# A change to a kernel

A Trainium2 kernel in raw Bass. Each change is traced through the code before it is run; then its result is given, and at the end why.

## The inputs

From the reference program:

~~~python
D_MODEL = 1024
BATCH = 1
SEQ = 512
DEPTH = 2
DEC_BATCH = 8
DEC_SEQ = 8
PAST_LEN = 1024
PAGE_SIZE = 128
N_EVEN = (DEPTH + 1) // 2
N_ODD = DEPTH // 2
ATT_HEADS = 8
HEAD_DIM = 64
ATT_WIDTH = ATT_HEADS * HEAD_DIM
MOBA_BLOCK = 256
MOBA_TOPK = 3
Q_BLOCK = 128
LRU_WIDTH = 512
LRU_BLOCKS = 8
LRU_BLOCK_DIM = LRU_WIDTH // LRU_BLOCKS
LRU_C = 8.0
CONV_W = 4
EVEN_IN = 3 * ATT_WIDTH + 2 * LRU_WIDTH
EVEN_MIX = ATT_WIDTH + LRU_WIDTH
SSD_INNER = 2 * D_MODEL
SSD_HEAD_DIM = 64
SSD_HEADS = SSD_INNER // SSD_HEAD_DIM
SSD_GROUPS = 8
SSD_HPG = SSD_HEADS // SSD_GROUPS
SSD_STATE = 128
SSD_CHUNK = 128
SSD_CONV_DIM = SSD_INNER + 2 * SSD_GROUPS * SSD_STATE
SSD_IN = SSD_INNER + SSD_CONV_DIM + SSD_HEADS
D_FF = 2816
N_EXPERTS = 8
TOP_K = 2
D_FF_EXPERT = 1408
DN_ALPHA = (2 * DEPTH) ** 0.25
DN_BETA = (8 * DEPTH) ** -0.25
LN_EPS = 1e-5
RMS_EPS = 1e-6
kernel_name = 'moba_rglru_ssd_hybrid_step'
F32 = jnp.float32
~~~

The reference program's inputs, by name, type and shape:

~~~text
x_prompt: float32 [1, 512, 1024]
x_sample: float32 [8, 8, 1024]
cache_k: float32 [1, 80, 128, 8, 64]
cache_v: float32 [1, 80, 128, 8, 64]
page_table: int32 [8, 8]
state_lru_h: float32 [1, 8, 512]
state_lru_conv: float32 [1, 8, 3, 512]
state_ssm: float32 [1, 8, 32, 64, 128]
state_ssd_conv: float32 [1, 8, 3, 4096]
w_in_even: float32 [1, 1024, 2560]
lru_conv_w: float32 [1, 4, 512]
lru_conv_b: float32 [1, 512]
lru_w_a: float32 [1, 8, 64, 64]
lru_b_a: float32 [1, 8, 64]
lru_w_x: float32 [1, 8, 64, 64]
lru_b_x: float32 [1, 8, 64]
lru_lambda: float32 [1, 8, 64]
w_out_even: float32 [1, 1024, 1024]
ssd_w_in: float32 [1, 1024, 6176]
ssd_conv_w: float32 [1, 4, 4096]
ssd_conv_b: float32 [1, 4096]
ssd_dt_bias: float32 [1, 32]
ssd_a_log: float32 [1, 32]
ssd_d: float32 [1, 32]
ssd_norm_g: float32 [1, 2048]
ssd_w_out: float32 [1, 2048, 1024]
ffn_w1: float32 [1, 1024, 2816]
ffn_w3: float32 [1, 1024, 2816]
ffn_w2: float32 [1, 2816, 1024]
moe_router: float32 [1, 1024, 8]
moe_w1: float32 [1, 8, 1024, 1408]
moe_w3: float32 [1, 8, 1024, 1408]
moe_w2: float32 [1, 8, 1408, 1024]
ln_mix_g: float32 [2, 1024]
ln_mix_b: float32 [2, 1024]
ln_ffn_g: float32 [2, 1024]
ln_ffn_b: float32 [2, 1024]
~~~

## The kernel

This version passes the check below. Parts that the changes do not touch are left out, as marked.

~~~python
from contextlib import ExitStack
import numpy as np
import concourse.bass as bass
from concourse import mybir
F32 = mybir.dt.float32
F32R = mybir.dt.float32r
I32 = mybir.dt.int32
ALU = mybir.AluOpType
ACT = mybir.ActivationFunctionType
AX = mybir.AxisListType.X
ds = bass.ds
P = 128
D = 1024
KD = D // P
SEQ, DEC_B, DEC_T = 512, 8, 8
NS = DEC_B * DEC_T
T = SEQ + NS
HALF = T // 2
# ... lines 19 to 30 left out
FF = 2816
SG, SH, SN = 8, 32, 128
XT, BC = 2048 // P, 8
XBC = XT + 2 * BC
SCONV = XBC * P
SIN = 2048 + SCONV + SH
NE, FE, FET = 8, 1408, 1408 // P
ALPHA = float(4 ** 0.25)
LN_EPS, RMS_EPS = 1e-5, 1e-6
NEG = -1e30
SLOTS = 4
KMAX = 11
CW = 2 * P
RAW = 3
# ... lines 45 to 51 left out
C_XBC = C_L2 + KD // 2
C_DT = C_XBC + XBC // 2
C_Z = C_DT + 1
C_L6 = C_Z + XT // 2
C_MOE = C_L6 + KD
PER_E = FET + KD // 2
NSLOT = 6
# ... lines 59 to 62 left out
FROUNDS = FF // FE
# ... lines 64 to 67 left out
        self.eng, self.sem, self.n, self.turn = eng, sem, 0, 0
# ... lines 69 to 79 left out
        self.sem, self.at = sem, {n: i + 1 for i, n in enumerate(names)}
    def __getitem__(self, name):
        return self.at[name]
def build(nc, I, O):
    ctx = ExitStack()
    with ctx:
        def sb(name, shape, dt=F32):
            return ctx.enter_context(nc.sbuf_tensor(name, shape, dt))
        def sem(name):
            return ctx.enter_context(nc.semaphore(name))
        ring = sb("ring", [P, SLOTS, KMAX, CW])
        ring_base = nc.sbuf_base - 4 * SLOTS * KMAX * CW
        xT = sb("xT", [P, KD, T])
# ... lines 93 to 100 left out
        ones = sb("ones", [P, P])
# ... lines 102 to 115 left out
        eps = sb("eps", [P, 2])
        pages = sb("pages", [1, DEC_B * NPAGES], I32)
        stat = sb("stat", [P, 160])
        before = sb("before", [P, P])
# ... lines 120 to 127 left out
        ps = ctx.enter_context(nc.psum_tensor("ps", [P, 8, 512], F32))
        def at(off, *dims):
            n = int(np.prod(dims))
            assert off + n <= ARENA, (off, dims, ARENA)
            v = arena[:, off:off + n]
            if len(dims) == 2:
                return v.rearrange("p (a b) -> p a b", a=dims[0])
            if len(dims) == 3:
                return v.rearrange("p (a b c) -> p a b c", a=dims[0], b=dims[1])
            return v
# ... lines 138 to 168 left out
        w_l2 = at(18688, KD, D)
# ... lines 170 to 174 left out
        qa = [spare(t, 2560, DEC_B // 2, 2, 32) for t in range(AT)]
        xf_h, xf_l = split_at("xf_h", 0, KD, T), split_at("xf_l", 4608, KD, T)
# ... lines 177 to 183 stand in the diff
        acc = at(27648 + 4 * PADT, 2, PADT)
        x_raw = [spare(0, 2048 * n, KD, CW) for n in range(2)]
        SLOT = KMAX * CW
        in_dt = split_spare("in_dt", C_DT % SLOTS, 0, KD, CW)
        xw_h = [split_spare("xw_h0", 0, 4096, KD, P), split_spare("xw_h1", 3, 0, KD, P)]
        xw_l = [split_spare("xw_l0", 3, 1024, KD, P), in_dt[:, :, P:CW]]
        assert C_DT % SLOTS == 2 and 4096 + KD * P <= 2 * SLOT
# ... lines 191 to 194 left out
        dec_m = e_flat[0:NS, 0:256].rearrange("p (h t b) -> p h t b", h=2, t=XT)
# ... lines 196 to 226 left out
        def slot_views(n, where, off, base):
            raw = where[:, off:off + 2048]
            lo = nc.alloc_sbuf_tensor_at(f"blk_lo{n}", [P, 2048], F32R, offset=base + 4 * off)
            hi = nc.alloc_sbuf_tensor_at(f"blk_hi{n}", [P, 2048], F32R, offset=base + 4 * (off + 2048))
# ... lines 231 to 265 left out
        ln_g = [par[:, 1, 48:56], par[:, 1, 80:88], par[:, 1, 56:64], par[:, 1, 88:96]]
        ln_b = [par[:, 1, 64:72], par[:, 1, 96:104], par[:, 1, 72:80], par[:, 1, 104:112]]
# ... lines 268 to 271 left out
        loaded = [sem(f"loaded{s}") for s in range(SLOTS)]
        moe_loaded = [sem(f"moe_loaded{s}") for s in range(RAW)]
        used = sem("used")
# ... lines 275 to 281 left out
        stages = ["l1", "l2", "xb", "z", "l6"]
        first = dict(l1=C_L1, l2=C_L2, xb=C_XBC, dt=C_DT, z=C_Z, l6=C_L6)
        per_unit = dict(l6=2)
        def done(stage, n):
            return SLOTS + first[stage] + per_unit.get(stage, 1) * (n + 1)
# ... lines 287 to 294 stand in the diff
        tp_mm, tp_up, out_mm, out_up = [sem(n) for n in ("tp_mm", "tp_up", "out_mm", "out_up")]
        v_in, v_in_last = [sem(f"v_in{n}") for n in range(2)], [sem(f"v_in_last{n}") for n in range(2)]
# ... lines 297 to 313 left out
        w_hi, w_lo, w_used = sem("w_hi"), sem("w_lo"), sem("w_used")
# ... lines 315 to 336 left out
        def z_bank(t):
            return (0, 2, 6)[t % 3]
        def l2_bank(d):
            b = (0, 4, 6, 2)[d % 4]
            return ps[:, b:b + 2, 0:HALF]
# ... lines 342 to 383 left out
        def _(sp):
# ... lines 385 to 491 left out
            sp.wait_ge(ss_out, 16 * XT)
            sp.wait_ge(y_ok, XT)
            w6 = I["ssd_w_out"][0]
            for m in range(1, NZ + KD):
                j, h = (m - NZ) // 2, (m - NZ) % 2
                if m >= 2:
                    sp.wait_ge(w_lo, LO0 + z_last(m - 2) + 1)
                for dst, src in (pair(w, 0, KD, m * CW) if m < NZ else pair(w6, 8 * h, 8, j * CW))(z_raw[m % 2]):
                    sp.dma_start(dst, src).then_inc(loaded[(C_Z + m) % SLOTS], 16)
            def moe_block(r, e, b):
# ... lines 502 to 506 left out
                else:
# ... lines 508 to 510 left out
                    sp.dma_start(raw[:, 0:m * D].rearrange("p (f n) -> p f n", f=m), w[:, f:f + m, :]).then_inc(here, 16)
# ... lines 512 to 517 stand in the diff
            st = sp.dma_start
            st(O["ssd_conv_prompt"][0, 0], tail_s[0:HIST, :]).then_inc(tl_out, 16)
# ... lines 520 to 525 left out
            st(ln_row_g, I["ln_ffn_g"][1:2, :].broadcast_to([P, D])).then_inc(in_par, 16)
            st(ln_row_b, I["ln_ffn_b"][1:2, :].broadcast_to([P, D])).then_inc(in_par, 16)
# ... lines 528 to 557 left out
        def _(pool):
# ... lines 559 to 618 left out
            pool.wait_ge(free["l1"], 8)
# ... lines 620 to 634 left out
            for t_, pn, sn, out in ((k_tok, "k_prompt", "k_sample", k_out), (v_tok, "v_prompt", "v_sample", v_out)):
                pool.wait_ge(kvt_up, 4 if out is k_out else 8)
                pool.wait_ge(kvt_up_a, 4 if out is k_out else 8)
                st(O[pn][0, 0].rearrange("(c p) h d -> p c (h d)", p=P), t_[:, 0:NCH, :]).then_inc(out, 16)
                st(O[sn][0].rearrange("b t h d -> (b t) (h d)"), t_[0:NS, NCH, :]).then_inc(out, 16)
            for s in range(NA):
# ... lines 641 to 643 left out
                for hh in range(2):
                    rc = stat[:, 144 + 2 * (s % 2) + hh:145 + 2 * (s % 2) + hh]
                    pool.tensor_tensor(pp[s % 2][hh][:, 0:w], pp[s % 2][hh][:, 0:w], rc.broadcast_to([P, w]), ALU.mult).then_inc(pn_ok, 1)
                if s + 4 < NA:
# ... lines 648 to 654 stand in the diff
            def by_sequence(g):
                pool.wait_ge(pre_up, 4 * g + PRE_UP["small"])
# ... lines 657 to 702 left out
            pool.wait_ge(ss_out, 16 * XT)
# ... lines 704 to 707 left out
        def _(pe):
            mmul, tr = pe.matmul, pe.transpose
            pe.sem_inc(used, SLOTS)
            def unit(stage, n, bank, parts, X, M=P):
                pe.wait_ge(free[stage], n + 1)
# ... lines 713 to 715 left out
                for s, v, _, _, _ in parts:
                    pe.wait_ge(s, v)
                tiles = 1 if M < P else 2
                for q, (_, _, slot, k0, nk) in enumerate(parts):
                    for j in range(tiles):
                        for k in range(nk):
                            for h in range(2):
                                last = mmul(ps[0:M, bank + 2 * j + h, 0:HALF], slot[:, k, j * P:j * P + M],
                                            X[:, k0 + k, HALF * h:HALF * (h + 1)],
                                            start=(k0 + k == 0), stop=(k0 + k == total - 1))
# ... lines 726 to 748 stand in the diff
                    pe.wait_ge(xt_up, u - 3)
                for q in range(4):
                    if u < 8:
                        last = tr(ps[0:27, 4 + u % 4, q * P:(q + 1) * P], ssd_tail[:, 4 * u + q, :], ident[:])
                    else:
                        last = tr(ps[0:36, 4 + u % 4, q * P:(q + 1) * P], lru_tail[:, q, :], ident[:])
                last.then_inc(xt_mm, 1)
# ... lines 756 to 776 left out
            pe.wait_ge(free["l1"], 2 + L1_GATES)
# ... lines 778 to 909 left out
            for s in range(NA + 5):
# ... lines 911 to 942 left out
                if pr is not None:
# ... lines 944 to 947 left out
                        l2_half(2, range(4, 8), True, False)
            pe.wait_ge(out_up, len(OUTS))
# ... lines 950 to 958 stand in the diff
                if n >= 2:
                    pe.wait_ge(f_bank, n - 1)
# ... lines 961 to 977 stand in the diff
            mmul(ps[:, 7, 0:5 * SH], ones[0:1, :], dt_row[:].rearrange("p c h -> p (c h)"), start=True, stop=False, skip_group_check=True)
            for k in range(KD):
                pe.wait_ge(ln_out, KD + k + 1)
                for c, (m, c0) in enumerate(CHUNKS):
                    for r in ((0,) if m == P else (0, NS)):
                        last = mmul(ps[r:r + m, 7, c * SH:(c + 1) * SH], xT[:, k, c0:c0 + m], ring[:, C_DT % SLOTS, k, 0:SH],
                                    start=False, stop=(k == KD - 1), skip_group_check=True)
            last.then_inc(pe_step.sem, 1)
            def xb_unit(n, j):
                pe.wait_ge(free["xb"], n + 1)
                if j == 1:
                    pe.wait_ge(dve_step.sem, dve_step["dt_a"])
                for q in range(2):
                    pe.wait_ge(w_lo, 2 * RAW + TILES * FROUNDS + 2 * n + q + 1)
                    for part_, (w, a) in enumerate(((xw_h[q], xs_h), (xw_l[q], xs_h), (xw_h[q], xs_l))):
                        for k in range(KD):
                            if j == 0 and q == 0 and part_ == 0:
                                pe.wait_ge(x_lo, KD + k + 1)
# ... lines 996 to 998 left out
                    last.then_inc(w_used if q == 0 else used, 1)
# ... lines 1000 to 1002 left out
            pe.wait_ge(free["xb"], XU - SLOTS + 1)
# ... lines 1004 to 1132 left out
            pe.wait_ge(y_ok, XT)
            pe.wait_ge(ss_ok, 2 * XT)
# ... lines 1135 to 1142 left out
            def z_products(i, bank, first, final, ready):
                for part_, w in enumerate((wz_h, wz_l, wz_h)):
                    if part_ < 2:
                        pe.wait_ge(w_lo if part_ else w_hi, (LO0 if part_ else HI0) + i + 1)
                    for k in range(KD):
                        x = ready(part_ == 2, k)
                        for h in range(2):
                            last = mmul(ps[:, bank + h, 0:HALF], w[i % 3][:, k, :], x[:, HALF * h:HALF * (h + 1)],
                                        start=(first and part_ == 0 and k == 0), stop=(final and part_ == 2 and k == KD - 1))
                last.then_inc(w_used, 1)
            for i in range(XT):
                def ready(low, k):
                    if i == 0:
                        pe.wait_ge(x_lo if low else x_hi, (2 * KD if low else 0) + k + 1)
                    return (xz_l if low else xz_h)[:, k, :]
                if i >= 3:
                    pe.wait_ge(free["z"], i - 2)
                z_products(i, z_bank(i), True, True, ready)
                if i >= 2 and i % 2 == 0:
                    z_sums(i // 2 - 1)
# ... lines 1163 to 1170 stand in the diff
                            pe.wait_ge(yl_ok if low else yh_ok, 4 * h + k // 2 + 1)
                        return (y_l if low else y_h)[:, 8 * h + k, :]
# ... lines 1173 to 1178 stand in the diff
                pe.wait_ge(ln_out, 2 * KD + k + 1)
                for h in range(2):
                    last = mmul(ps[0:NE, h, 0:HALF], router[:, k, :], xT[:, k, HALF * h:HALF * (h + 1)], start=(k == 0), stop=(k == KD - 1))
            last.then_inc(pe_step.sem, 1)
            def token_rows(n):
                m, c0 = CHUNKS[n // 2]
                pe.wait_ge(xt_up, 9 + n - 3 if n >= 4 else 6 + n)
                for k in range(4):
                    last = tr(ps[0:m, 4 + n % 4, k * P:(k + 1) * P], xT[:, 4 * (n % 2) + k, c0:c0 + m], ident[:])
# ... lines 1188 to 1221 left out
            def up_tile(r, f):
                pe.wait_ge(up_free, FET * r + f + 1)
                for j in range(2):
# ... lines 1225 to 1230 left out
                    _, wh, wl = blk[b % NSLOT]
# ... lines 1232 to 1239 left out
            def down_tile(r, f):
# ... lines 1241 to 1244 left out
                _, wh, wl = blk[b % NSLOT]
# ... lines 1246 to 1279 left out
            for c, (m, c0) in enumerate(CHUNKS):
                if c >= 2:
                    pe.wait_ge(end_dve, END_DVE[f"row{c - 2}"])
                for g in range(2):
                    for q, (u, y) in enumerate(((0, yl_h), (0, yl_l), (1, yl_h), (1, yl_l))):
                        if c == 0:
                            s_ = dve_step if y is yl_l else act_step
                            pe.wait_ge(s_.sem, s_[f"y{'l' if y is yl_l else 'h'}{2 * g + u}"])
# ... lines 1288 to 1290 left out
        def _(act):
# ... lines 1292 to 1307 left out
            ld(shist_in[0:DEC_B * HIST, :], I["state_ssd_conv"][0].rearrange("b t d -> (b t) d")).then_inc(in_par, 16)
            def banks(b):
# ... lines 1310 to 1333 stand in the diff
                    f(tail_s[0:27, u * 512:(u + 1) * 512], ps[0:27, 4 + u % 4, :], ACT.Copy).then_inc(xt_up, 1)
                else:
                    f(tail_l[0:36, :], ps[0:36, 4 + u % 4, :], ACT.Copy).then_inc(xt_up, 1)
# ... lines 1337 to 1339 left out
            def l1(n):
                act.wait_ge(used, done("l1", n))
                f(halves(proj[:, 2 * L1_ORDER[n] + 1, :]), banks(L1_BANK[n] + 2), ACT.Copy).then_inc(free_act1, 1)
# ... lines 1343 to 1345 left out
            f(stat[:, 8:12], stat[:, 4:8], ACT.Exp, scale=-1.0).then_inc(act_step.sem, 1)
            act.wait_ge(dve_step.sem, dve_step["lam_u"])
            f(stat[:, 16:20], stat[:, 12:16], ACT.Ln).then_inc(act_step.sem, 1)
            for n in range(4, L1_GATES):
                l1(n)
            for t in range(LT):
                act.wait_ge(gr_mm, t + 1)
                f(halves(lru_a[:, t * T:(t + 1) * T]), banks(2 * t), ACT.Sigmoid, bias=b_gate[0][:, t:t + 1]).then_inc(gr_ok, 1)
            for t in range(LT):
                act.wait_ge(gi_mm, t + 1)
                f(halves(lru_i[:, t * T:(t + 1) * T]), banks(2 * t), ACT.Sigmoid, bias=b_gate[1][:, t:t + 1]).then_inc(gi_ok, 1)
# ... lines 1357 to 1361 left out
            f(lru_t[:], lru_t[:], ACT.Sqrt).then_inc(act_step.sem, 1)
            def tokens(n):
                act.wait_ge(kvt_tr, n + 1)
                dst = (k_tok if n < 4 else v_tok)
                f(dst[0:NS, NCH, (n % 4) * P:(n % 4 + 1) * P], ps[0:NS, TOK_BANK[n] + 1, 0:P], ACT.Copy).then_inc(kvt_up_a, 1)
# ... lines 1367 to 1413 left out
            def heads_out(pr):
                act.wait_ge(out_mm, OUTS["pv_s", pr] + 1)
                f(o_s[:].rearrange("p b n -> p (b n)"), ps[:, 3, 0:2 * P], ACT.Copy).then_inc(out_up, 1)
            for s in range(NA + 5):
# ... lines 1418 to 1436 left out
                if pr is not None:
# ... lines 1438 to 1440 left out
            act.sem_inc(w_used, RAW)
            def f_round(n):
                u, m = n % TILES, n // 2
                K = KD if u // 2 < FET else FET
                if n % 2 == 0:
# ... lines 1446 to 1455 stand in the diff
                        f_round(u)
                if n % PER_E < FET:
                    act.wait_ge(w_used, RAW + 2 * n + 2)
# ... lines 1459 to 1464 stand in the diff
                    act.wait_ge(loaded[c % SLOTS], 32 * (c // SLOTS + 1 + (c % SLOTS == C_DT % SLOTS)))
                    act.wait_ge(w_used, RAW + TILES * FROUNDS + n)
# ... lines 1467 to 1476 stand in the diff
                act.wait_ge(used, done("xb", n))
                act.wait_ge(cv_y, n + 1)
                b, s = 4 * (j % 2), 2 * (j % 2)
                f(raw[:, s:s + 2, HIST:HIST + HALF], ps[:, b:b + 4:2, 0:HALF], ACT.Copy)
                f(raw[:, s:s + 2, HIST + HALF:HIST + SEQ], ps[:, b + 1:b + 4:2, 0:SEQ - HALF], ACT.Copy)
                for q in range(2):
                    smp = raw[:, s + q, HIST + SEQ:].rearrange("p (b t) -> p b t", t=HIST + DEC_T)
                    last = f(smp[:, :, HIST:], ps[:, b + 1 + 2 * q, SEQ - HALF:HALF].rearrange("p (b t) -> p b t", t=DEC_T), ACT.Copy)
                last.then_inc(free["xb"], 1)
# ... lines 1486 to 1558 left out
            def z_round(i):
# ... lines 1560 to 1563 left out
                f(wz_h[i % 3][:], z_raw[m % 2][:, 0:KD, q * P:(q + 1) * P], ACT.Copy).then_inc(w_hi, 1)
            def z_root(n):
# ... lines 1566 to 1568 left out
                f(halves(z_r), banks(4), ACT.Sqrt, bias=eps[:, 1:2], scale=1.0 / (2 * P)).then_inc(z_rt, 1)
            def y_high(n):
                act.wait_ge(z_ok, n + 1)
                f(y_h[:, 2 * n:2 * n + 2, :], xbc[:, 2 * n:2 * n + 2, :], ACT.Copy).then_inc(yh_ok, 1)
            act.wait_ge(y_ok, XT)
            act.wait_ge(ss_ok, 2 * XT)
            z_round(0)
            for k in range(KD):
                f(xz_h[:, k, :], xT[:, k, :], ACT.Copy).then_inc(x_hi, 1)
            z_round(1)
            act.wait_ge(ss_out, 16 * XT)
            z_round(2)
            for i in range(XT):
                act.wait_ge(w_used, USED0 + i + 1)
                if i >= 2:
                    act.wait_ge(z_gate, i - 1)
                f(halves(z_s[:, i % 2, :]), banks(z_bank(i)), ACT.Silu).then_inc(free["z"], 1)
                z_round(i + 3)
                if i % 2:
# ... lines 1588 to 1593 left out
                    f(z_q[:], xbc[:, 2 * n:2 * n + 2, :], ACT.Square).then_inc(z_sqd, 1)
            y_high(NZ - 2)
            z_root(NZ - 1)
# ... lines 1597 to 1603 stand in the diff
                raw, hi, _ = blk[b % NSLOT]
                act.wait_ge(blk_in[b % NSLOT], 16 * (3 * r + b // NSLOT + 1))
                f(hi[:, 0:width(b)], raw[:, 0:width(b)], ACT.Copy).then_inc(blk_hi, 1)
            def sorted_hi(r):
                act.wait_ge(xg_tr, r + 1)
                for s in range(4):
                    f(xgs[:, 2 * s:2 * s + 2, 0, :], ps[:, s, 0:2 * CAP].rearrange("p (k n) -> p k n", k=2), ACT.Copy).then_inc(xs_hi, 1)
            for n in range(10):
                m = CHUNKS[n // 2][0]
                act.wait_ge(xt_mm, 9 + n + 1)
                f(xt[0:m, n // 2, 512 * (n % 2):512 * (n % 2) + 512], ps[0:m, 4 + n % 4, :], ACT.Copy).then_inc(xt_up, 1)
# ... lines 1615 to 1625 left out
            def hidden_hi(r, v):
                act.wait_ge(hm_ok, FET * r + v + 1)
                f(hs[:, 2 * CAP * v:2 * CAP * v + CAP], e_m[:, v % 2, :], ACT.Copy).then_inc(hh_ok, 1)
            def up_round(r):
                for v in range(FET):
                    act.wait_ge(up_mm, 2 * FET * r + 2 * v + 2)
                    act.wait_ge(up_free, FET * r + v + 2)
                    f(e_l[:], ps[:, 2 * (v % 2):2 * (v % 2) + 2, CAP:2 * CAP], ACT.Copy).then_inc(lc_ok, 1)
# ... lines 1634 to 1662 left out
            for g in range(2):
                for u in range(2):
                    f(yl_h[:, u, 512 * g:512 * g + 512], ps[:, 4 + 2 * u + g, :], ACT.Copy).then_inc(act_step.sem, 1)
            sm, nm, vs, sd = [stat[:, 8 * n:8 * n + 5] for n in range(4)]
            def row_sum(c):
                m = CHUNKS[c][0]
                act.wait_ge(end_dve, END_DVE[f"row{c}"])
                f(junk[c % 2][0:m], xt[0:m, c, :], ACT.Identity, accum_out=sm[0:m, c:c + 1]).then_inc(end_act, 1)
            def row_std(c):
                m = CHUNKS[c][0]
                act.wait_ge(end_dve, END_DVE[f"mean{c}"])
                f(junk[2][0:m], xt[0:m, c, :], ACT.Square, bias=nm[0:m, c:c + 1], accum_out=vs[0:m, c:c + 1]).then_inc(end_act, 1)
                act.wait_ge(end_act, END_ACT[f"std{c}"] - 1)
                f(sd[0:m, c:c + 1], vs[0:m, c:c + 1], ACT.Sqrt, bias=eps[0:m, 0:1], scale=1.0 / D).then_inc(end_act, 1)
# ... lines 1677 to 1682 left out
        def _(dve):
            link = Chain(dve, dve_c)
            tt, tsc, stt, cp = dve.tensor_tensor, dve.tensor_scalar, dve.scalar_tensor_tensor, dve.tensor_copy
            def banks(b):
# ... lines 1687 to 1708 stand in the diff
                cp(xT[:, k, 0:SEQ], ps[:, b, :])
                cp(xT[:, k, SEQ:T], ps[:, b + 1, 0:NS]).then_inc(x_up, 1)
# ... lines 1711 to 1720 left out
            dve.sem_inc(free["l1"], 2)
            def l1(n):
                dve.wait_ge(used, done("l1", n))
                cp(halves(proj[:, 2 * L1_ORDER[n], :]), banks(L1_BANK[n])).then_inc(free["l1"], 1)
# ... lines 1725 to 1727 left out
            dve.wait_ge(free["l1"], 4)
# ... lines 1729 to 1843 left out
            def choose(pr):
# ... lines 1845 to 1861 left out
                tsc(stat[:, 40:44], pen, stat[:, 44:45], None, ALU.add).then_inc(s_bias, 1)
            def normalise_s(pr):
# ... lines 1864 to 1866 left out
                tsc(p_s[pr % 2], p_s[pr % 2], stat[:, 138:139], None, ALU.mult).then_inc(s_pn, 1)
            for s in range(NA + 5):
# ... lines 1869 to 1877 left out
                if back_pr(s) is not None:
# ... lines 1879 to 1881 left out
                if pr is not None:
# ... lines 1883 to 1886 left out
                    turned(s - 1)
                if s < NA and s % 4 == 2:
# ... lines 1889 to 1908 stand in the diff
            for n in range(PER_E * FROUNDS):
                r, v = n // PER_E, n % PER_E
                for u in (2 * n + 3, 2 * n + 4):
                    if u < TILES * FROUNDS:
                        f_rest(u)
                if v < FET:
                    dve.wait_ge(f_silu, FET * r + v + 1)
                    if n:
                        dve.wait_ge(f_hid, FET * r + v)
                    tt(halves(f_m[:]), halves(f_s[:]), banks(4 * (n % 2) + 2), ALU.mult).then_inc(f_bank, 1)
# ... lines 1919 to 1939 stand in the diff
            for hh in range(2):
                r = 64 * hh
                cp(d_exp[r:r + 64, :], d_row[r:r + 64, hh:SH:2])
            link(cp(dt_t[0], ps[:, 7, 0:5 * SH]))
            stt(dt_t[1], dt_t[0], -1.0, dt_t[0], ALU.mult, ALU.max).then_inc(dve_step.sem, 1)
            link(dve.memset(raw[:, :, 0:HIST], 0.0))
            dve.sem_inc(cv_y, 2)
            def conv(n, j):
                dve.wait_ge(free["xb"], n + 3)
# ... lines 1949 to 2102 left out
            def y_rest(n):
                dve.wait_ge(yh_ok, n + 1)
                tt(y_l[:, 2 * n:2 * n + 2, :], xbc[:, 2 * n:2 * n + 2, :], y_h[:, 2 * n:2 * n + 2, :].bitcast(F32), ALU.subtract).then_inc(yl_ok, 1)
# ... lines 2106 to 2110 left out
            dve.wait_ge(ss_out, 16 * XT)
            for k in range(KD):
                dve.wait_ge(x_hi, k + 1)
                tt(xz_l[:, k, :], xT[:, k, :], xz_h[:, k, :].bitcast(F32), ALU.subtract).then_inc(x_lo, 1)
            z_rest(1)
            z_rest(2)
            for i in range(XT):
                v = xbc[:, i, :]
                dve.wait_ge(free["z"], i + 1)
# ... lines 2120 to 2129 left out
            y_rest(NZ - 1)
            for t in range(KD):
# ... lines 2132 to 2141 stand in the diff
            def gw(off, *dims):
                v = g_w[:, off:off + int(np.prod(dims))]
# ... lines 2144 to 2147 left out
            cp(halves(logit_rows[0:NE, :]), ps[0:NE, 0:2, 0:HALF]).then_inc(dve_step.sem, 1)
# ... lines 2149 to 2170 left out
            tt(g_w[:, 255:260], best[:, 1], best[:, 0], ALU.subtract).then_inc(dve_step.sem, 1)
# ... lines 2172 to 2204 left out
            def blk_rest(r, b):
                raw, hi, lo = blk[b % NSLOT]
# ... lines 2207 to 2342 left out
    arrays, I, O = {}, {}, {}
# ... lines 2344 to 2346 left out
        I[name] = nc.dram_tensor("in_" + name, a.shape, mybir.dt.from_np(a.dtype), kind="ExternalInput").ap()
# ... lines 2348 to 2352 left out
~~~

## The check

Each version is built for the chip and then run in the instruction-level simulator with its race detector on. The run must end, and the outputs must be finite and agree with the reference within bounds. A version can fail by a data race, a semaphore race, a deadlock, NaN or inf, wrong values, a read of memory that it has not written, or a refusal by the build. The simulator fills memory that was never written with NaN and refuses most reads of bytes that still belong to an earlier tile.

## Change 1, to the kernel above

~~~diff
--- before.py
+++ after.py
@@ -177,7 +177,13 @@
         hid_h, hid_l = split_at("hid_h", 9216, FET, T), split_at("hid_l", 15552, FET, T)
         fw_h, fw_l = split_at("fw_h", 21888, RAW, KMAX, P), split_at("fw_l", 26112, RAW, KMAX, P)
         f_s, f_m = at(30336, T), at(30912, T)
-        ln_mem = [(at(b, KD, T), at(b + 4608, T), at(b + 5184, T)) for b in (15552, 0, 15552, 15552)]
+        ln_sqs = [[at(T * k, T) for k in range(KD)], [at(T * k, T) for k in range(KD)],
+                  [at(22528 + T * k, T) for k in range(6)] + [at(21312 + T * k, T) for k in range(2)]]
+        ln_sum, ln_shift, ln_sqsum, ln_std_t, ln_rstd, ln_mean = [
+            [at(off, T) for off in offs] for offs in (
+                (4608, 4608, 18432), (10368, 6912, 19008), (5184, 5184, 19584),
+                (10944, 7488, 20160), (9216, 5760, 20736), (9792, 6336, 8192))]
+        LN_K, LN_S, LN_Q = (2, 6, 4), (0, 0, 0), (4, 2, 2)
         xbc = at(0, XBC, T)
         xs_h, xs_l = split_at("xs_h", 18432, KD, T), split_at("xs_l", 23040, KD, T)
         raw = at(27648, 4, PADT)
@@ -287,8 +293,14 @@
         free = {s: sem(f"free_{s}") for s in stages}
         free_act1 = sem("free_act1")
         f_bank, f_silu, f_hid, x_lo = sem("f_bank"), sem("f_silu"), sem("f_hid"), sem("x_lo")
-        ln_ready = sem("ln_ready")
-        ln_mu, ln_c, ln_sq, ln_var, ln_std, ln_n, ln_out = [sem(f"ln_{n}") for n in ("mu", "c", "sq", "var", "std", "n", "out")]
+        ln_c, ln_sq, ln_d, ln_n, ln_hi, ln_out = [sem(f"ln_{n}") for n in ("c", "sq", "d", "n", "hi", "out")]
+        ln_dve, ln_pe, ln_act = [sem(f"ln_{n}") for n in ("dve", "pe", "act")]
+        def by_dve(n, what):
+            return 6 * n + ("sum4", "shift", "sum6", "sq6", "mean", "var").index(what) + 1
+        def by_pe(n, what):
+            return 3 * n + ("first", "mean", "sq").index(what) + 1
+        def by_act(n, what):
+            return 2 * n + ("mean2", "std").index(what) + 1
         gr_mm, gr_ok, gi_mm, gi_ok = [sem(n) for n in ("gr_mm", "gr_ok", "gi_mm", "gi_ok")]
         kvt_tr, kvt_up, kvt_up_a, k_out, v_out = [sem(n) for n in ("kvt_tr", "kvt_up", "kvt_up_a", "k_out", "v_out")]
         qz_ok, sc_mm, mx_ok, ex_ok, rc_ok, pn_ok = [sem(n) for n in ("qz_ok", "sc_mm", "mx_ok", "ex_ok", "rc_ok", "pn_ok")]
@@ -512,6 +524,7 @@
             sp.wait_ge(fs_out, 16 * SG)
             sp.wait_ge(ss_out, 16 * XT)
             sp.wait_ge(w_used, USED0 + NZT)
+            sp.wait_ge(ln_dve, by_dve(2, "sq6"))
             for b in range(NSLOT):
                 moe_block(0, 0, b)
             sp.wait_ge(xt_up, 9)
@@ -648,7 +661,7 @@
                     pool.wait_ge(pn_ok, 2 * s + 2)
                     pool.wait_ge(sc_mm, s + 1)
                     q_zeroed(s + 4)
-            pool.wait_ge(ln_ready, 1)
+            pool.wait_ge(used, done("l2", 3))
             link(pool.memset(blank[:], 0.0))
             pool.dma_start(XG.rearrange("(n p) d -> p n d", p=P), blank[:].unsqueeze(1).broadcast_to([P, ROWS // P, D])).then_inc(blank_out, 16)
             pool.dma_start(YG.rearrange("(n p) d -> p n d", p=P), blank[:].unsqueeze(1).broadcast_to([P, ROWS // P, D])).then_inc(blank_out, 16)
@@ -726,23 +739,31 @@
                     last.then_inc(used, 1)
             def part(c, i=0, k0=0, nk=KD):
                 return (loaded[c % SLOTS], 32 * (c // SLOTS + 1 + i), ring[:, c % SLOTS], k0, nk)
+            def column_sums(bank, v, start, stop):
+                for h in range(2):
+                    last = mmul(ps[:, bank + h, 0:HALF], ones[:], v[:, HALF * h:HALF * (h + 1)], start=start, stop=stop)
+                return last
+            def ln_first_mean(n):
+                pe.wait_ge(ln_dve, by_dve(n, "sum4"))
+                column_sums(LN_K[n], ln_sum[n], True, True).then_inc(ln_pe, 1)
             def layer_norm(n):
-                sq = ln_mem[n][0]
-                pe.wait_ge(ln_ready, n + 1)
-                for k in range(KD):
-                    for h in range(2):
-                        last = mmul(ps[:, h, 0:HALF], ones[:], xT[:, k, HALF * h:HALF * (h + 1)], start=(k == 0), stop=(k == KD - 1))
-                last.then_inc(ln_mu, 1)
+                pe.wait_ge(ln_dve, by_dve(n, "sum6"))
+                column_sums(LN_S[n], ln_sum[n], True, False)
+                pe.wait_ge(ln_c, KD * n + 7)
+                column_sums(LN_S[n], xT[:, 6, :], False, False)
+                pe.wait_ge(ln_dve, by_dve(n, "sq6"))
+                column_sums(LN_Q[n], ln_sqsum[n], True, False)
                 if n == 2:
-                    for u in range(4):
+                    for u in range(2):
                         tails(u)
-                for k in range(KD):
+                pe.wait_ge(ln_c, KD * n + 8)
+                column_sums(LN_S[n], xT[:, 7, :], False, True).then_inc(ln_pe, 1)
+                for k in (6, 7):
                     pe.wait_ge(ln_sq, KD * n + k + 1)
-                    for h in range(2):
-                        last = mmul(ps[:, 2 + h, 0:HALF], ones[:], sq[:, k, HALF * h:HALF * (h + 1)], start=(k == 0), stop=(k == KD - 1))
-                last.then_inc(ln_var, 1)
+                    last = column_sums(LN_Q[n], ln_sqs[n][k], False, k == 7)
+                last.then_inc(ln_pe, 1)
                 if n == 2:
-                    for u in range(4, 9):
+                    for u in range(2, 9):
                         tails(u)
             def tails(u):
                 if u >= 4:
@@ -950,9 +971,13 @@
             for d in range(KD):
                 if d >= 4 and d % 2 == 0:
                     pe.wait_ge(free["l2"], d // 2 - 1)
+                if d == 7:
+                    pe.wait_ge(ln_dve, by_dve(0, "shift"))
                 if d >= 3:
                     l2_half(d, range(4, 8), True, False)
                 l2_half(d, range(4), False, True)
+                if d == 4:
+                    ln_first_mean(0)
             layer_norm(0)
             for n in range(PER_E * FROUNDS):
                 r, v = n // PER_E, n % PER_E
@@ -961,17 +986,37 @@
                 if v == FET:
                     pe.wait_ge(f_hid, FET * (r + 1))
                 K, a_h, a_l = (KD, xf_h, xf_l) if v < FET else (FET, hid_h, hid_l)
+                if n == 0:
+                    pe.wait_ge(w_lo, 2 * RAW + 2)
+                    for k in range(KD):
+                        pe.wait_ge(ln_hi, k + 1)
+                        for j in range(2):
+                            for w in (fw_h, fw_l):
+                                for h in range(2):
+                                    mmul(ps[:, 2 * j + h, 0:HALF], w[:, j, k, :], xf_h[:, k, HALF * h:HALF * (h + 1)],
+                                         start=(k == 0 and w is fw_h), stop=False)
+                    for j in range(2):
+                        for k in range(KD):
+                            if j == 0:
+                                pe.wait_ge(x_lo, k + 1)
+                            for h in range(2):
+                                last = mmul(ps[:, 2 * j + h, 0:HALF], fw_h[:, j, k, :], xf_l[:, k, HALF * h:HALF * (h + 1)],
+                                            start=False, stop=(k == KD - 1))
+                        last.then_inc(w_used, 1)
+                    continue
                 for j in range(2):
                     u = 2 * v + j
                     pe.wait_ge(w_lo, 2 * RAW + 1 + u + TILES * r)
+                    if n == PER_E * FROUNDS - 1 and j == 1:
+                        pe.wait_ge(ln_dve, by_dve(1, "shift"))
                     for q, (w, a) in enumerate(((fw_h, a_h), (fw_l, a_h), (fw_h, a_l))):
                         for k in range(K):
-                            if n == 0 and j == 0 and q == 0:
-                                pe.wait_ge(x_lo, k + 1)
                             for h in range(2):
                                 last = mmul(ps[:, 4 * (n % 2) + 2 * j + h, 0:HALF], w[:, u % RAW, k, :], a[:, k, HALF * h:HALF * (h + 1)],
                                             start=(q == 0 and k == 0), stop=(q == 2 and k == K - 1))
                     last.then_inc(w_used, 1)
+                    if n == PER_E * FROUNDS - 2 and j == 0:
+                        ln_first_mean(1)
             layer_norm(1)
             pe.wait_ge(in_small, 64)
             pe.wait_ge(loaded[C_DT % SLOTS], 32 * (C_XBC // SLOTS + 1))
@@ -1163,8 +1208,10 @@
             for t in range(KD):
                 if t < 3:
                     pe.wait_ge(free["z"], XT + t - 2)
+                elif t < 7:
+                    pe.wait_ge(free["l6"], t - 2)
                 else:
-                    pe.wait_ge(free["l6"], t - 2)
+                    pe.wait_ge(ln_c, 2 * KD + 5)
                 for h in range(2):
                     def ready(low, k):
                         if t == 0 and k % 2 == 0:
@@ -1173,6 +1220,8 @@
                     z_products(XT + 2 * t + h, z_bank(XT + t), h == 0, h == 1, ready)
                     if t == 0 and h == 0:
                         z_sums(NZ - 1)
+                    if t == 4 and h == 0:
+                        ln_first_mean(2)
             layer_norm(2)
             pe.wait_ge(in_small, 64)
             for k in range(KD):
@@ -1310,24 +1359,19 @@
                 return ps[:, b:b + 2, 0:HALF]
             def halves(v):
                 return v.rearrange("p (h n) -> p h n", h=2)
-            def layer_norm(n):
-                sq, std, _ = ln_mem[n]
-                for k in range(KD):
-                    act.wait_ge(ln_c, KD * n + k + 1)
-                    f(sq[:, k, :], xT[:, k, :], ACT.Square).then_inc(ln_sq, 1)
-                if n == 2:
-                    for u in range(4):
-                        tails(u)
-                act.wait_ge(ln_var, n + 1)
-                f(halves(std), banks(2), ACT.Sqrt, bias=eps[:, 0:1], scale=1.0 / D).then_inc(ln_std, 1)
-                if n == 2:
-                    for u in range(4, 9):
-                        tails(u)
-                for k in range(KD):
-                    act.wait_ge(ln_n, KD * n + k + 1)
-                    if n < 2:
-                        f((xf_h, xs_h)[n][:, k, :], xT[:, k, :], ACT.Identity, bias=ln_b[n][:, k:k + 1], scale=ln_g[n][:, k:k + 1])
-                    f(xT[:, k, :], xT[:, k, :], ACT.Identity, bias=ln_b[n][:, k:k + 1], scale=ln_g[n][:, k:k + 1]).then_inc(ln_out, 1)
+            def square(n, k):
+                act.wait_ge(ln_c, KD * n + k + 1)
+                f(ln_sqs[n][k], xT[:, k, :], ACT.Square).then_inc(ln_sq, 1)
+            def mean_squared(n):
+                act.wait_ge(ln_dve, by_dve(n, "mean"))
+                f(ln_shift[n], ln_mean[n], ACT.Square).then_inc(ln_act, 1)
+            def deviation(n):
+                act.wait_ge(ln_dve, by_dve(n, "var"))
+                f(ln_std_t[n], ln_std_t[n], ACT.Sqrt, bias=eps[:, 0:1]).then_inc(ln_act, 1)
+            def warm_sqrt():
+                f(stat[:, 159:160], eps[:, 0:1], ACT.Sqrt)
+            def scaled(n, k, out):
+                return f(out, xT[:, k, :], ACT.Identity, bias=ln_b[n][:, k:k + 1], scale=ln_g[n][:, k:k + 1])
             def tails(u):
                 act.wait_ge(xt_mm, u + 1)
                 if u < 8:
@@ -1446,10 +1490,22 @@
                     act.wait_ge(moe_loaded[m % RAW], 32 * (m // RAW + 1))
                 act.wait_ge(w_used, n + 1)
                 f(fw_h[:, n % RAW, 0:K, :], ring[:, m % RAW, 0:K, (n % 2) * P:(n % 2 + 1) * P], ACT.Copy).then_inc(w_hi, 1)
+            for k in range(6):
+                square(0, k)
+            warm_sqrt()
             act.wait_ge(used, done("l2", 3))
-            for n in range(RAW):
-                f_round(n)
-            layer_norm(0)
+            f_round(0)
+            square(0, 6)
+            square(0, 7)
+            f_round(1)
+            mean_squared(0)
+            deviation(0)
+            f_round(2)
+            for k in range(KD):
+                act.wait_ge(ln_n, k + 1)
+                scaled(0, k, xf_h[:, k, :]).then_inc(ln_hi, 1)
+            for k in range(KD):
+                scaled(0, k, xT[:, k, :]).then_inc(ln_out, 1)
             for n in range(PER_E * FROUNDS):
                 for u in (2 * n + 3, 2 * n + 4):
                     if u < TILES * FROUNDS:
@@ -1459,6 +1515,12 @@
                     if n:
                         act.wait_ge(f_bank, n)
                     f(halves(f_s[:]), banks(4 * (n % 2)), ACT.Silu).then_inc(f_silu, 1)
+                if n == PER_E * FROUNDS - 2:
+                    for k in range(4):
+                        square(1, k)
+            for k in (4, 5):
+                square(1, k)
+            warm_sqrt()
             def x_round(n, q):
                 if q == 0:
                     c = C_XBC + n
@@ -1467,10 +1529,19 @@
                 else:
                     act.wait_ge(used, SLOTS + C_XBC + n)
                 f(xw_h[q][:], x_raw[n % 2][:, :, q * P:(q + 1) * P], ACT.Copy).then_inc(w_hi, 1)
+            square(1, 6)
+            square(1, 7)
             act.wait_ge(blank_out, 32)
             x_round(0, 0)
+            mean_squared(1)
+            deviation(1)
             x_round(0, 1)
-            layer_norm(1)
+            for k in range(KD):
+                act.wait_ge(ln_n, KD + k + 1)
+                scaled(1, k, xT[:, k, :]).then_inc(ln_out, 1)
+            for k in range(KD):
+                act.wait_ge(ln_out, KD + k + 1)
+                f(xs_h[:, k, :], xT[:, k, :], ACT.Copy).then_inc(ln_hi, 1)
             act.sem_inc(free["xb"], 2)
             act.sem_inc(cv_s, 1)
             def raw_out(n, j):
@@ -1597,7 +1668,24 @@
             y_high(NZ - 1)
             for i in range(XT + 3, NZT):
                 z_round(i)
-            layer_norm(2)
+                if i == XT + 12:
+                    for k in range(4):
+                        square(2, k)
+            for k in (4, 5):
+                square(2, k)
+            warm_sqrt()
+            square(2, 6)
+            square(2, 7)
+            for u in range(2):
+                tails(u)
+            mean_squared(2)
+            tails(2)
+            deviation(2)
+            for u in range(3, 9):
+                tails(u)
+            for k in range(KD):
+                act.wait_ge(ln_n, 2 * KD + k + 1)
+                scaled(2, k, xT[:, k, :]).then_inc(ln_out, 1)
             def width(b):
                 return 1024 if b in (UPB - 2, UPB - 1, BLOCKS - 1) else 2048
             def blk_round(r, b):
@@ -1687,22 +1775,48 @@
                 return ps[:, b:b + 2, 0:HALF]
             def halves(v):
                 return v.rearrange("p (h n) -> p h n", h=2)
-            def layer_norm(n):
-                _, std, rstd = ln_mem[n]
-                dve.wait_ge(ln_mu, n + 1)
-                mu = banks(0)
-                link(tsc(halves(std), mu, 1.0 / D, None, ALU.mult))
+            def ln_add(n, k):
+                if k == 1:
+                    return tt(ln_sum[n], xT[:, 0, :], xT[:, 1, :], ALU.add)
+                return tt(ln_sum[n], ln_sum[n], xT[:, k, :], ALU.add)
+            def ln_shifts(n, alpha):
+                dve.wait_ge(ln_pe, by_pe(n, "first"))
+                tsc(halves(ln_shift[n]), banks(LN_K[n]), 1.0 / (4 * P), None, ALU.mult).then_inc(ln_dve, 1)
+                dve.wait_ge(ln_dve, by_dve(n, "shift"))
+                for k in range(4, KD):
+                    y = xT[:, k, :]
+                    i = stt(y, y, ALPHA, ln_shift[n], ALU.mult, ALU.subtract) if alpha else tt(y, y, ln_shift[n], ALU.subtract)
+                link(i)
+                for k in range(4):
+                    tt(xT[:, k, :], xT[:, k, :], ln_shift[n], ALU.subtract).then_inc(ln_c, 1)
+            def ln_tile(n, k, bank):
+                tt(halves(xT[:, k, :]), halves(xT[:, k, :]), banks(bank), ALU.add).then_inc(ln_c, 1)
+            def ln_partial(n):
+                dve.wait_ge(ln_c, KD * n + 6)
+                tt(ln_sum[n], xT[:, 4, :], xT[:, 5, :], ALU.add).then_inc(ln_dve, 1)
+                for k in range(1, 6):
+                    dve.wait_ge(ln_sq, KD * n + k + 1)
+                    i = tt(ln_sqsum[n], ln_sqs[n][0] if k == 1 else ln_sqsum[n], ln_sqs[n][k], ALU.add)
+                    if k < 5:
+                        link(i)
+                i.then_inc(ln_dve, 1)
+            def layer_norm(n, while_root):
+                y = [xT[:, k, :] for k in range(KD)]
+                dve.wait_ge(ln_pe, by_pe(n, "mean"))
+                tsc(halves(ln_mean[n]), banks(LN_S[n]), 1.0 / D, None, ALU.mult).then_inc(ln_dve, 1)
+                dve.wait_ge(ln_dve, by_dve(n, "mean"))
+                tt(y[0], y[0], ln_mean[n], ALU.subtract).then_inc(ln_d, 1)
+                dve.wait_ge(ln_pe, by_pe(n, "sq"))
+                dve.wait_ge(ln_act, by_act(n, "mean2"))
+                stt(halves(ln_std_t[n]), banks(LN_Q[n]), 1.0 / D, halves(ln_shift[n]), ALU.mult, ALU.subtract).then_inc(ln_dve, 1)
+                while_root()
+                dve.wait_ge(ln_act, by_act(n, "std"))
+                link(dve.reciprocal(ln_rstd[n], ln_std_t[n]))
                 for k in range(KD):
-                    tt(xT[:, k, :], xT[:, k, :], std[:], ALU.subtract).then_inc(ln_c, 1)
-                dve.wait_ge(ln_std, n + 1)
-                link(dve.reciprocal(rstd[:], std[:]))
-                for k in range(KD):
-                    tt(xT[:, k, :], xT[:, k, :], rstd[:], ALU.mult).then_inc(ln_n, 1)
-            def residual(stage, n, bank, last=None):
-                dve.wait_ge(used, done(stage, n))
-                for q in range(2):
-                    i = stt(halves(xT[:, 2 * n + q, :]), halves(xT[:, 2 * n + q, :]), ALPHA, banks(bank + 2 * q), ALU.mult, ALU.add)
-                i.then_inc(last or free[stage], 1)
+                    if k + 1 < KD:
+                        tt(y[k + 1], y[k + 1], ln_mean[n], ALU.subtract).then_inc(ln_d, 1)
+                    dve.wait_ge(ln_d, KD * n + k + 1)
+                    tt(y[k], y[k], ln_rstd[n], ALU.mult).then_inc(ln_n, 1)
             for k in range(KD):
                 dve.wait_ge(x_tr, k + 1)
                 b = 2 * (k % 4)
@@ -1889,20 +2003,33 @@
                     block_stats(s // 4, 0)
                 if s >= 4 and s % 4 == 0 and s <= NA:
                     choose(s // 4 - 1)
-            for j in range(KD // 2):
-                dve.wait_ge(used, done("l2", j))
-                for d in (2 * j, 2 * j + 1):
-                    i = stt(halves(xT[:, d, :]), halves(xT[:, d, :]), ALPHA, l2_bank(d), ALU.mult, ALU.add)
-                i.then_inc(ln_ready if j == 3 else free["l2"], 1)
             def f_rest(n):
                 u, m = n % TILES, n // 2
                 K = KD if u // 2 < FET else FET
                 dve.wait_ge(w_hi, n + 1)
                 tt(fw_l[:, n % RAW, 0:K, :], ring[:, m % RAW, 0:K, (n % 2) * P:(n % 2 + 1) * P], fw_h[:, n % RAW, 0:K, :].bitcast(F32),
                    ALU.subtract).then_inc(w_lo, 1)
-            for n in range(RAW):
-                f_rest(n)
-            layer_norm(0)
+            for j in range(KD // 2):
+                dve.wait_ge(used, done("l2", j))
+                if j < 2:
+                    for d in (2 * j, 2 * j + 1):
+                        i = stt(halves(xT[:, d, :]), halves(xT[:, d, :]), ALPHA, l2_bank(d), ALU.mult, ALU.add)
+                    i.then_inc(free["l2"], 1)
+                    dve.wait_ge(free["l2"], j + 1)
+                    if j == 0:
+                        link(ln_add(0, 1))
+                    else:
+                        link(ln_add(0, 2))
+                        ln_add(0, 3).then_inc(ln_dve, 1)
+                        ln_shifts(0, True)
+                else:
+                    for d in (2 * j, 2 * j + 1):
+                        ln_tile(0, d, (0, 4, 6, 2)[d % 4])
+                    if j == 2:
+                        ln_partial(0)
+            f_rest(0)
+            layer_norm(0, lambda: f_rest(1))
+            f_rest(2)
             for k in range(KD):
                 dve.wait_ge(ln_out, k + 1)
                 tt(xf_l[:, k, :], xT[:, k, :], xf_h[:, k, :].bitcast(F32), ALU.subtract).then_inc(x_lo, 1)
@@ -1919,21 +2046,35 @@
                     dve.wait_ge(f_bank, n + 1)
                     link(cp(hid_h[:, v, :], f_m[:]))
                     tt(hid_l[:, v, :], f_m[:], hid_h[:, v, :].bitcast(F32), ALU.subtract).then_inc(f_hid, 1)
-                else:
+                elif r == 0 or v < FET + 2:
                     dve.wait_ge(w_used, RAW + 2 * n + 2)
                     for q in range(2):
                         y = halves(xT[:, 2 * (v - FET) + q, :])
                         p = banks(4 * (n % 2) + 2 * q)
                         i = stt(y, y, ALPHA, p, ALU.mult, ALU.add) if r == 0 else tt(y, y, p, ALU.add)
-                    i.then_inc(ln_ready if n == PER_E * FROUNDS - 1 else f_bank, 1)
+                    i.then_inc(f_bank, 1)
+                    if r:
+                        dve.wait_ge(f_bank, n + 1)
+                        if v == FET:
+                            link(ln_add(1, 1))
+                        else:
+                            link(ln_add(1, 2))
+                            ln_add(1, 3).then_inc(ln_dve, 1)
+                else:
+                    if v == FET + 2:
+                        ln_shifts(1, False)
+                    dve.wait_ge(w_used, RAW + 2 * n + 2)
+                    for q in range(2):
+                        ln_tile(1, 2 * (v - FET) + q, 4 * (n % 2) + 2 * q)
+                    if v == FET + 2:
+                        ln_partial(1)
             def x_rest(n, q):
                 dve.wait_ge(w_hi, TILES * FROUNDS + 2 * n + q + 1)
                 tt(xw_l[q][:], x_raw[n % 2][:, :, q * P:(q + 1) * P], xw_h[q][:].bitcast(F32), ALU.subtract).then_inc(w_lo, 1)
-            x_rest(0, 0)
+            layer_norm(1, lambda: x_rest(0, 0))
             x_rest(0, 1)
-            layer_norm(1)
             for k in range(KD):
-                dve.wait_ge(ln_out, KD + k + 1)
+                dve.wait_ge(ln_hi, KD + k + 1)
                 tt(xs_l[:, k, :], xT[:, k, :], xs_h[:, k, :].bitcast(F32), ALU.subtract).then_inc(x_lo, 1)
             dve.wait_ge(pe_step.sem, pe_step["dt_mm"])
             dve.wait_ge(in_small, 64)
@@ -2132,10 +2273,23 @@
                 for i in (XT + 2 * t + 3, XT + 2 * t + 4):
                     if i < NZT:
                         z_rest(i)
+                    if i == XT + 11:
+                        ln_shifts(2, True)
                 dve.wait_ge(w_used, USED0 + XT + 2 * t + 2)
-                y = halves(xT[:, t, :])
-                stt(y, y, ALPHA, banks(z_bank(XT + t)), ALU.mult, ALU.add).then_inc(ln_ready if t == KD - 1 else free["l6"], 1)
-            layer_norm(2)
+                if t < 4:
+                    y = halves(xT[:, t, :])
+                    stt(y, y, ALPHA, banks(z_bank(XT + t)), ALU.mult, ALU.add).then_inc(free["l6"], 1)
+                    if t:
+                        dve.wait_ge(free["l6"], t + 1)
+                        if t < 3:
+                            link(ln_add(2, t))
+                        else:
+                            ln_add(2, t).then_inc(ln_dve, 1)
+                else:
+                    ln_tile(2, t, z_bank(XT + t))
+                    if t == 5:
+                        ln_partial(2)
+            layer_norm(2, lambda: None)
             dve.wait_ge(ln_out, 3 * KD)
             lg = stat[:, 40:80]
             l3 = lg.rearrange("p (c e) -> p c e", c=5)
~~~

### Trace

1. The diff, hunk by hunk.
 - Views: `ln_mem` becomes `ln_sqs`, `ln_sum`, `ln_shift`, `ln_sqsum`, `ln_std_t`, `ln_rstd`, `ln_mean`, with banks `LN_K`, `LN_S`, `LN_Q`.
 - Semaphores: `ln_ready/mu/var/std` go; `ln_d/hi/dve/pe/act` come (8 to 9).
 - sp waits for `sq6` before MoE blocks; pool waits on `used` instead of `ln_ready`.
 - PE: `column_sums`, `ln_first_mean`, a new `layer_norm`, waits at l2 d=7, a special n=0, n=28 and n=29, and l6 t=4 and t=7.
 - ACT: squares move forward; mean2, root and scaling are split; xs_h becomes a copy.
 - DVE: shift, partial sums and per-tile adds; `f_rest` moves ahead of l2; l2, FFN and l6 residuals are reworked.

2. Arithmetic. K is the column sum of tiles 0..3 divided by `4 * P` = 512. Does the mean omit tiles 0..3, since `ln_partial` restarts `ln_sum` with tiles 4+5? After subtracting K, those four tiles sum to zero up to rounding, so (t4+t5+t6+t7)/1024 is the shifted mean. Squares cover 0..5 in `ln_sqsum`, then 6 and 7. `stt` gives sums/D minus mean². For n=0 and n=2, tiles 4..7 get ALPHA·x−K before the branch; tiles 0..3 already hold ALPHA. For n=1, ALPHA came in r=0, so `alpha=False` is right.

3. Counts. `ln_dve` per norm: sum4, shift, sum6, sq6, mean, var, six increments in `by_dve` order. `ln_pe`: first, mean, sq. `ln_act`: mean2, std. `ln_c`: four in `ln_shifts`, four in `ln_tile`. `ln_d`: y0, then y1..y7, eight; multiplying y0 waits 1 and y7 waits 8. `ln_hi` gets eight for n=0, then eight for n=1. Each of these has one producing engine, so no mixed increment appears.

4. Norm 0 PSUM. l2 banks are 0,4,6,2 by d%4. `ln_first_mean(0)` comes after d=4 and writes banks 2,3, last used by d=3. DVE read d=3 at j=1 before sum4, which PE awaits. d=7 rewrites bank 2 only after `shift`. LN_S bank 0 held d=4 and LN_Q bank 4 held d=5; both `ln_tile` reads precede sum6. DVE may then read 6 and 2 while PE writes 0 and 4, which are other banks. `free["l2"]` now gets two increments; PE asks for 1 at d=4 and 2 at d=6.

5. Norm 0 progress. Does DVE j=1 block PE? It waits for `first`; PE reaches it with d=4, which needs `free["l2"]` 1 only. At j=2 DVE waits for squares through 5; ACT has those before its `used` wait. Then ACT does f_round(0), squares 6,7, f_round(1); DVE does f_rest(0), mean. PE finishes squares, DVE emits var, runs f_rest(1), whose `w_hi` is already raised, and waits std. The chain completes.

6. Norm 0 memory. Squares lie at 0..4608, then xf_h overwrites them. PE's read of squares 6,7 raises `sq`, which leads to var, std, `ln_n`, then the ACT write. DVE's reads precede it too. `ln_sum` and `ln_sqsum` at 4608..5760 give way to xf_l, after `ln_out`. rstd, mean, shift, std at 9216..11520 give way to hid_h, written by DVE later. mean² replaces K in `ln_shift` after DVE's `mean` increment, which follows every read of K. What lived at 0..11520 during l2 is in left-out lines.

7. FFN n=0. PE waits `w_lo` 2·3+2 = 8, both tiles, then `ln_hi` per k. Start fires once per bank pair with k=0 and fw_h; fw_l and xf_l accumulate; stop at k=7. Pairs 0,1 and 2,3 are distinct banks. xT is overwritten behind all xf_h copies in ACT's queue, and xf_l waits `ln_out`.

8. Norm 1. PER_E is 15, so rounds run 0..29. n=26 and 27 hold tiles 0..3, n=28 banks 0..3 tiles 4,5, n=29 banks 4..7 tiles 6,7. LN_K bank 6 was n=27's, read before sum4. n=29 asks `f_bank` 28, exactly rounds 0..27; its j=1 waits `shift` before bank 6. LN_S 0 and LN_Q 2 follow n=28's reads. f_round(59) needs `w_used` 60, that is 57 products, through n=28 j=0, which precedes the first mean; sum4 comes from n=27. No cycle.

9. Norm 1 memory. Squares 0..4608 and scalars up to 8064 lie inside xf_h and xf_l, last read at n=25. The first write, `ln_add(1, 1)`, follows `w_used` for n=26. hid_h at 9216 stays intact for n=28, 29. xs_h at 18432 covers hid_l and part of fw_h, after PE's `sq`. xs_l waits `ln_hi`, hence xs_h.

10. Norm 2 PSUM. t=0..7 use banks 2,6,0,2,6,0,2,6. LN_K is 4, shared with z_sums; the last z product path feeds y before l6 can finish, so its reader has passed. t=7 rewrites bank 6 after `ln_c` 21, tile 4's read. LN_S 0 follows tile 5. LN_Q 2 held t=6: PE waits `ln_c` 23 first, so that closes. tails(0,1) use 4,5; tails(2) on 6 follows `ln_c` 24.

11. Norm 2 progress. DVE calls `ln_shifts` after z_rest(27) at t=4; PE's first mean needs product 24 and sum4 from t=3. `ln_partial` at t=5 needs squares 4,5, which ACT issues after z_round(31). That needs product 28 (t=6, h=0): z_rest(28) was done at t=4 and `free["l6"]` 4 comes from t=3. So it runs. Raw weights for m=15 need z_rest(27), done before the shift. No cycle. PE emits tails(0,1) before its `mean` increment, and ACT drains them before mean2.

12. Norm 2 memory. Scalars use 18432..21312, squares 21312..25984, mean 8192..8768. The 8192 slot lies in xbc tile 14, whose readers precede the y halves used by PE. The y, wz, tail and blk placements are left out. The sp wait for `sq6` guards raw block loads over squares 0..3.

13. Legality. `stt` for var has one PSUM input; the Trainium skill's PSUM page says a VectorE instruction may take at most one, and the other is SBUF. The writes are fp32. `warm_sqrt` writes stat column 159 from initialised eps, inside 160 columns.

14. Forecast. The riskiest access is the forward placement of squares and sums in the arena while l2 and l6 still run; the printed views close it for norm 1, and for the others only part is visible. For PSUM the riskiest write is LN_Q on bank 2, closed by `pe.wait_ge(ln_c, KD * n + 7)`. No printed line leads to a failure, so a pass is expected, with the unseen arena neighbours, a data race, as the main doubt.

Verdict before the run: it passes the check (chance of passing: 77 in 100).

### Result

The version failed with a semaphore race.

~~~text
SemaphoreRace: PE (I-8326) waits for semaphore $102 loaded2 >= 128, which can be met by SP (I-2058) (incremented it to 112), SP (I-2059) (incremented it to 128) and also by SP (I-2078) (incremented it to 144), SP (I-2083) (incremented it to 160): on hardware the wait may pass after either.
~~~

## Trying a fix

PE's wait is the one before the dt products: `32 * (C_XBC // SLOTS + 1)` is 128, so `C_XBC // SLOTS` is 3. SP's increments to 112 and 128 are likely the dt load; those to 144 and 160 are likely raw block 0, for which ACT's `x_round(0, 0)` waits at 32 * (3 + 1 + 1) = 160. Formerly that round preceded ACT's norm 1 squares, and PE's norm awaited the squares, so all four increments came before PE's wait. The change put `square(1, 6)` and `square(1, 7)` ahead of `x_round(0, 0)`. PE now leaves `layer_norm(1)` without that ordering. A repair must order 144 and 160 around the wait. Counting them in PE's wait keeps the early squares; moving the squares back would undo the overlap.

~~~diff
--- before.py
+++ after.py
@@ -1020,5 +1020,5 @@
             layer_norm(1)
             pe.wait_ge(in_small, 64)
-            pe.wait_ge(loaded[C_DT % SLOTS], 32 * (C_XBC // SLOTS + 1))
+            pe.wait_ge(loaded[C_DT % SLOTS], 32 * (C_XBC // SLOTS + 2))
             mmul(ps[:, 7, 0:5 * SH], ones[0:1, :], dt_row[:].rearrange("p c h -> p (c h)"), start=True, stop=False, skip_group_check=True)
             for k in range(KD):
~~~

At 160 the wait counts all four increments. The next load on `loaded2`, block 4, likely needs a raw buffer freed through `xb_unit` products, which PE issues after the wait. Deadlock is unlikely: the former ACT order already awaited 160 before PE could finish norm 1, so that load needs nothing later. The remaining risk is a second fault behind this one, most likely in norm 2, whose arena neighbours are partly left out. Chance of passing: 75 in 100.

The patched version passed the check.

The run confirms the count: PE's wait now includes both raw-block increments, and the early squares stay. The patch cures the wait's ambiguity; it gives up only the `dt_row` product's start before the raw block lands. "A repair must order 144 and 160 around the wait" is too strict: ordering them after the counted increments would also do. The loads' identities and block 4's gate were guesses at left-out lines. The patched version was not run on a chip.

## Why change 1 failed

An increment that a wait does not count is safe if it is ordered after the wait or after the increments that the wait counts. The Trainium skill's DMA page warns that a shared count can pass before data lands. PE's statistics used to stand behind ACT's larger wait. The ring reads still do, through `pe.wait_ge(ln_out, KD + k + 1)`, so the printed order protects their data on a chip.

The trace in hindsight. No step visited `pe.wait_ge(loaded[C_DT % SLOTS], 32 * (C_XBC // SLOTS + 1))`, an unchanged line just after `layer_norm(1)`. Step 3 checked only semaphores of the norms for mixed producers. Steps 8 and 9 followed norm 1's banks and memory, and did not mention that PE's statistics no longer wait behind ACT's x rounds.

The printed ACT wait, with `(c % SLOTS == C_DT % SLOTS)` adding one, shows that slot 2 carries one load more than PE counted, and the diff shows the squares moving ahead of it. Step 14's "No printed line leads to a failure" is therefore false, and its main doubt, a data race in the arena, was not the fault.

Step 12 also erred: 8192..8768 spans `xbc` tiles 14 and 15, since T is 576 and tile 15 starts at 8640. In the patched version the check found no second fault behind the first.

To carry over. When a change moves work ahead of a semaphore wait in its engine's queue, check every other wait on that same semaphore with a lower count: an engine that was ordered behind the higher count through that work may now meet the lower one while increments that it does not count are in flight.
